# A change to a kernel

A Trainium2 kernel in raw Bass. Each change is traced through the code before it is run; then its result is given, and at the end why.

## The inputs

From the reference program:

~~~python
D_MODEL = 1024
BATCH = 1
SEQ = 256
DEPTH = 2
CHUNK = 64
N_MIXERS = 2
ROPE_THETA = 500000.0
EPS = 1e-6
A_HEADS = 16
A_KV_HEADS = 4
A_HEAD_DIM = 64
A_ROT = A_HEAD_DIM // 4
IDX_HEADS = 8
IDX_DIM = 64
IDX_ROT = IDX_DIM // 4
IDX_TOPK_MAX = 256
IDX_WEIGHT_SCALE = (IDX_HEADS ** -0.5) * (IDX_DIM ** -0.5)
A_QBLK = CHUNK
A_IN = A_HEADS * A_HEAD_DIM + 2 * A_KV_HEADS * A_HEAD_DIM + IDX_HEADS * IDX_DIM + IDX_DIM + IDX_HEADS
B_HEADS = 16
B_NOPE = 64
B_ROPE = 32
B_V = 64
B_Q_LORA = 384
B_KV_LORA = 256
B_QBLK = 128
B_IN = B_Q_LORA + B_KV_LORA + B_ROPE
D_FF = 4 * D_MODEL
N_A = (DEPTH + 1) // 2
N_B = DEPTH // 2
N_META = 16
POOL_WINDOWS = (2, 4, 8, 16)
N_POOL_GROUPS = len(POOL_WINDOWS)
POOL_GROUP = D_MODEL // N_POOL_GROUPS
DIFF_HEAD_DIM = 64
DIFF_HEADS = D_MODEL // (2 * DIFF_HEAD_DIM)
D_FF_2 = 256 * ((8 * D_MODEL // 3 + 255) // 256)
Q_BLOCK = 128
N_POOL_LAYERS = (DEPTH + 1) // 2
N_ATTN_LAYERS = DEPTH // 2
_drawn_inputs = setup_inputs
def setup_inputs(seed=0):
    out = dict(first_inputs(seed))
    for name, value in second_inputs(seed + 1).items():
        if name != "x":
            out[name + "_2"] = value
    return out
def setup_inputs(seed=0):
    import zlib
    import numpy as np
    out = dict(_drawn_inputs(seed))
    spreads = {}
    factors = {'b_q_norm': 8.0,
     'b_kv_norm': 8.0,
     'ffn_norm_post_2': 3.556,
     'mix_norm_post_2': 2.851,
     'attn_lambda_q1_2': 5.519,
     'attn_lambda_k1_2': 5.336,
     'attn_lambda_q2_2': 7.352,
     'attn_subln_2': 5.179}
    for name, (base, spread) in spreads.items():
        noise = np.random.default_rng([zlib.crc32(name.encode()), seed]).standard_normal(out[name].shape)
        drawn = base * np.exp(spread * noise) if base else spread * noise
        out[name] = __import__('jax').numpy.asarray(drawn.astype(out[name].dtype))
    for name, factor in factors.items():
        out[name] = (out[name] * factor).astype(out[name].dtype)
    return out
~~~

## The kernel

This version passes the check below. Parts that the changes do not touch are left out, as marked.

~~~python
from contextlib import ExitStack
import math
import numpy as np
import concourse.bass as bass
from concourse import mybir
F32 = mybir.dt.float32
F32R = mybir.dt.float32r
I32 = mybir.dt.int32
ACT = mybir.ActivationFunctionType
ALU = mybir.AluOpType
AX = mybir.AxisListType
ds = bass.ds
P = 128
D = 1024
# ... lines 15 to 18 left out
CHUNK = 64
# ... lines 20 to 52 left out
C_ID = 0
# ... lines 54 to 56 left out
C_RB = C_RA + P
C_CHUNK = C_RB + P
C_CAUSAL = C_CHUNK + 3 * P
C_ALL = C_CAUSAL + 2 * T2
# ... lines 61 to 68 left out
GAIN = {}
# ... lines 70 to 156 left out
        g.before = dict(read)
# ... lines 158 to 164 left out
def two_blocks_kernel(nc, A, consts, window, out):
# ... lines 166 to 168 left out
    with ctx:
# ... lines 170 to 186 left out
        X = place("x_state", [P, KD, T2])
# ... lines 188 to 194 left out
        cst = place("constants", [P, C_ALL])
# ... lines 196 to 202 left out
        tvar, tguess, tstep, trstd = (place(n, [P, 3]) for n in ("tokens_variance", "tokens_guess", "tokens_step",
# ... lines 204 to 213 left out
        rowsum = place("row_sums", [P, 4, 2])
        rowneg = place("row_neg_max", [P, 4, 2])
# ... lines 216 to 238 left out
        def alias(name, shape, dt=F32):
            t = place(name, shape, dt, offset=sub[0])
            sub[0] += 4 * int(np.prod(shape[1:]))
            assert sub[0] <= region_end, name
            return t
        Sm = [alias(f"scores{i}", [P, 2, T2]) for i in range(2)]
        Pr = [alias(f"probs{i}", [P, 2, T2]) for i in range(2)]
        PT = [alias(f"probs_T{i}", [P, 4, P]) for i in range(2)]
        O = alias("attn_out", [P, 2, D])
        per_layer = sub[0]
        qA = alias("a_q", [P, 8, SEQ])
        kA = alias("a_k", [P, 2, SEQ])
        vA = alias("a_v", [P, 2, KV_COLS])
        qiA = alias("a_qi", [P, 4, SEQ])
        kiA = alias("a_ki", [P, SEQ])
        wiF = alias("a_wi_features", [P, SEQ])
        wiA = alias("a_wi", [P, 2, IDX_HEADS])
        score = alias("a_score", [P, 2, SEQ])
        hide = alias("a_hide", [P, 2, SEQ], F32R)
        identA = alias("a_identity", [P, P], F32R)
        top8 = alias("a_top8", [P, 8])
        sub[0] = per_layer
# ... lines 261 to 266 stand in the diff
                   offset=region + (per_layer - region + 4 * B_HEADS * SEQ + LINE - 1) // LINE * LINE)
        OH = place("out_high", [P, KD, SEQ], F32R, offset=mixer + 64)
        sub[0] = per_layer
        qC = alias("c_q", [P, DIFF_HEADS, SEQ])
        kC = alias("c_k", [P, DIFF_HEADS, T2])
        vC = alias("c_v", [P, 3, D])
        ssC = alias("c_square_sums", [P, 2, DIFF_HEADS])
        vaC = alias("c_variance", [P, 2, DIFF_HEADS])
        guC = alias("c_guess", [P, 2, DIFF_HEADS])
        stC = alias("c_step", [P, 2, DIFF_HEADS])
        rsC = alias("c_rstd", [P, 2, DIFF_HEADS])
        identC = alias("c_identity", [P, P], F32R)
        maskC = alias("c_mask", [P, P], F32R)
        sub[0] = region
        Z = alias("pool_mixed", [P, 3, D])
# ... lines 282 to 285 left out
        meta_rows = alias("meta_rows", [META, D])
        vec_rows = [alias("vector_rows_a", [N_VEC_A, P]), alias("vector_rows_b", [N_VEC_B, P])]
        posi = alias("positions_int", [P, SEQ], I32)
        posf = alias("positions_float", [P, SEQ])
        ang = [alias(f"angle{i}", [P, SEQ]) for i in range(2)]
        turns = [alias(f"turns{i}", [P, SEQ]) for i in range(2)]
        half = [alias(f"half_sine{i}", [P, SEQ]) for i in range(2)]
        lrow = alias("lambda_rows", [P, 4, HD])
        lprod = alias("lambda_products", [P, 2, HD])
        xrows = F[:].rearrange("p k t -> p (k t)")[:, 0:2 * D].rearrange("p (i d) -> p i d", i=2)
        vF = F
        PIECES = [(i, h) for i in range(2) for h in range(DIFF_HEADS)]
# ... lines 298 to 302 left out
        ident = cst[:, C_ID:C_ID + P]
        rotA, rotB = cst[:, C_RA:C_RA + P], cst[:, C_RB:C_RB + P]
        acc = [ctx.enter_context(nc.psum_tensor(f"acc{i}", [P, 2, 512], F32)) for i in range(2)]
        sp = [ctx.enter_context(nc.psum_tensor(f"spare{i}", [P, 2, 512], F32)) for i in range(2)]
        normps = sp[1][:, 1]
        y_banks = [acc[0][:, 1], acc[1][:, 1], sp[0][:, 0], sp[0][:, 1]]
        x_banks = [sp[1][:, 0], acc[(G["ffn_down3"].u0 + KD) % 2][:, 0]]
        rstd2 = place("rstd_second", [P, T2], offset=region_end - 4 * T2)
        names = """x_in meta_in vec_in const_in window_in pos_in lambda_in w_landed0 w_landed1 w_high w_low w_used
            dve_evac act_evac ones_set ident_in gain_ready xrow_turned vec_turned x_ready post_sq sq_tile xg_high
# ... lines 313 to 319 stand in the diff
        block = ctx.enter_context(nc.Block())
        @block.sync
        def _(sp_):
            def load_chunk(c, src, it=None, per=0, parts=None):
                if c >= 2 or it is not None:
                    sp_.wait_ge(S["w_low"], at(c - 1, it, per))
                dst = raw[c % 2]
                if parts is None:
# ... lines 328 to 330 left out
                else:
                    k = src.shape[1]
                    wide = sum(n for _, n in parts)
# ... lines 334 to 409 left out
        def _(pool):
            pool.memset(ones[:], 1.0)
            pool.memset(eps[:], EPS).then_inc(S["ones_set"], 1)
            pool.wait_ge(S["ident_in"], 16)
            pool.wait_ge(S["const_in"], 16)
# ... lines 415 to 420 stand in the diff
            for h in range(B_HEADS):
                j, r = h // 4, h % 4 * B_ROPE
                pool.wait_ge(S["rope_done"], j + 1)
                pool.tensor_copy(qB[B_NOPE:B_QK, h, :], ta[(G["q_up"].u0 + j) % 2][r:r + B_ROPE, 1, 0:SEQ])\
# ... lines 425 to 428 left out
            pool.tensor_copy(identC[:], ident)
            pool.tensor_copy(maskC[:], cst[:, C_CAUSAL + META:C_CAUSAL + META + P]).then_inc(S["c_tables"], 1)
        @block.tensor
        def _(pe):
# ... lines 433 to 440 left out
            def three(dst, high_w, low_w, high, low, first, last):
                pe.matmul(dst, high_w, high, start=first, stop=False)
# ... lines 443 to 457 left out
            def keep_busy(bank, times, width=512):
                for _ in range(times):
                    pe.matmul(bank[:, 0:width], ones[:], cst[:, 0:width], start=True, stop=True)
            def short(tiles):
                pe.matmul(sp[0][:, 1, 0:SHORT], tiles[:, 0:P], tiles[:, 0:SHORT], start=True, stop=True)
            def wide(g, j, T0, T, ready=None, it=None, per=0, tiles=None, between=None, beside=None, high=XH, low=XL):
# ... lines 464 to 466 left out
                for k in range(KD):
                    if ready is not None and ready[k] is not None:
                        pe.wait_ge(*ready[k])
                    for m in range(2):
                        if tiles is None:
# ... lines 472 to 476 left out
                        if between is not None and k == 0 and m == 0:
                            between()
                    if beside is not None:
                        beside(k)
                ins.then_inc(S["w_used"], 1)
            def sum_tiles(T):
                first = n.get("sq_tile")
                n.add("sq_tile", 2)
                def beside(k):
                    if k < 2:
                        keep_busy(sp[0][:, 0], 1 + k, 256)
                    if k in (3, 5):
                        pe.wait_ge(S["sq_tile"], first + (k - 1) // 2)
                        for t in (k - 3, k - 2):
                            pe.matmul(normps[:, 0:T], ones[:], squares[:, t, 0:T], start=t == 0, stop=False)
                return beside
# ... lines 493 to 501 left out
            def oT_waits():
                waits = [None] * KD
                waits[0] = (S["oT_ready"], n.add("oT_ready", 4))
# ... lines 505 to 510 left out
            def down(g, T, K, chunks):
                kc = K // chunks
                def unit(j, it=None):
                    u = g.u0 + j
                    wait_unit(g, j, it, 2)
                    opening = it is None and j == 0
# ... lines 517 to 543 left out
            def up(g, T0, T, groups, outputs, idle, norm_sum=None, but=0):
                begin(g, but)
                keep_busy(sp[0][:, 0], idle)
                wide(g, 0, T0, T, xg_waits(groups), beside=None if norm_sum else sum_tiles(T))
                if norm_sum is None:
# ... lines 549 to 568 left out
            def turn_v(g, tiles, token_tiles, src=vF):
# ... lines 570 to 572 left out
                for t0, nt in token_tiles:
                    for first in range(0, tiles, 4):
                        if q >= 4:
                            pe.wait_ge(S["v_ready"], done + q - 3)
                        for m in range(first, min(first + 4, tiles)):
                            ins = pe.transpose(sp[(q // 2) % 2][0:nt, q % 2, (m - first) * P:(m - first + 1) * P],
                                               src[:, m, t0:t0 + nt], ident)
# ... lines 580 to 582 left out
            def turn_values(half, units, banks):
                pe.wait_ge(S["dve_evac"], G["qkv"].r0 + units)
                for bank, (t0, nt) in zip(banks, TOKENS):
                    for m in range(4):
                        ins = pe.transpose(bank[0:nt, m * P:(m + 1) * P], vF[:, 4 * half + m, t0:t0 + nt], ident)
                    ins.then_inc(S["v_turned"], 1)
# ... lines 589 to 595 stand in the diff
                    for c, (q, k) in enumerate(scores(*pieces[p])):
# ... lines 597 to 606 stand in the diff
                    ins.then_inc(S["s_full"], 1)
                def turn_probs(p):
                    pe.wait_ge(S[probs_by], n.add(probs_by))
                    if p >= 2:
                        pe.wait_ge(S["pt_ready"], t0 + p - 1)
                    for slot, (c, k0, nk) in enumerate(prob_tiles(pieces[p][0])):
                        ins = pe.transpose(acc[0][0:nk, p % 2, slot * P:(slot + 1) * P], Pr[p % 2][:, c, k0:k0 + nk],
                                           ident)
                    ins.then_inc(S["pt_full"], 1)
                def make_out(p):
                    pe.wait_ge(S["pt_ready"], t0 + p + 1)
                    if p >= 2:
                        pe.wait_ge(S["o_read"], o0 + p - 1)
                    tiles = prob_tiles(pieces[p][0])
                    for slot, (c, k0, nk) in enumerate(tiles):
                        v = values(*pieces[p], c, k0 // P, nk)
                        w = v.shape[1]
                        first = slot == 0 or tiles[slot - 1][0] != c
                        last = slot == len(tiles) - 1 or tiles[slot + 1][0] != c
                        ins = pe.matmul(acc[1][:, p % 2, c * w:(c + 1) * w], PT[p % 2][0:nk, slot, :], v,
                                        start=first, stop=last)
                    ins.then_inc(S["o_full"], 1)
                N = len(pieces)
                make_scores(0)
                for p in range(N + 2):
                    if p == 1:
# ... lines 633 to 639 stand in the diff
                        make_scores(p + 1)
                    if 1 <= p <= N:
                        if p <= len(idle):
                            keep_busy(acc[0][:, (p - 1) % 2], idle[p - 1], P)
# ... lines 644 to 646 left out
                n.add("s_read", N)
                n.add("pt_ready", N)
                n.add("o_read", N)
            def turn_out(signal, value):
                pe.wait_ge(S[signal], value)
                for i in range(2):
                    for half in range(2):
                        for k in range(4):
                            ins = pe.transpose(sp[i][:, half, k * P:(k + 1) * P],
                                               O[:, i, (4 * half + k) * P:(4 * half + k + 1) * P], ident)
                        ins.then_inc(S["o_turned"], 1)
            pe.wait_ge(S["ident_in"], 16)
            pe.wait_ge(S["x_in"], 32)
            for i in range(2):
                for halfk in range(2):
                    for k in range(4):
                        ins = pe.transpose(acc[i][:, halfk, k * P:(k + 1) * P],
                                           xrows[:, i, (4 * halfk + k) * P:(4 * halfk + k + 1) * P], ident)
# ... lines 665 to 667 left out
            for j, rows_ in enumerate((N_VEC_A, N_VEC_B)):
                pe.transpose(sp[1][:, j, 0:rows_], vec_rows[j][:, :], ident[0:rows_, 0:rows_])
            for k in range(KD):
                ins = pe.transpose(sp[0][:, 0, k * META:(k + 1) * META], meta_rows[:, k * P:(k + 1) * P],
                                   ident[0:META, 0:META])
# ... lines 673 to 693 left out
            for i in range(2):
                ins = pe.transpose(sp[1][:, 0, i * IDX_HEADS:(i + 1) * IDX_HEADS],
                                   wiF[0:IDX_HEADS, i * P:(i + 1) * P], ident[0:IDX_HEADS, 0:IDX_HEADS])
            ins.then_inc(S["wi_turned"], 1)
            keep_busy(acc[1][:, 0], 7)
            pe.wait_ge(S["q_ready"], n.add("q_ready"))
# ... lines 700 to 715 left out
            begin(G["a_out"])
            attention([(i, m) for i in range(2) for m in range(8)],
                      lambda i, m: [(qA[c * HD:(c + 1) * HD, m, i * P:(i + 1) * P],
                                     kA[c * HD:(c + 1) * HD, m // 4, 0:(i + 1) * P]) for c in range(2)],
# ... lines 720 to 726 stand in the diff
            for j in range(4):
                wide(g, j, META, SEQ, oT_waits() if j == 0 else None, high=OH, low=OL)
                if j == 0:
                    short(OH[:, 0])
# ... lines 731 to 746 left out
            wide(g, 2, META, SEQ, tiles=latent_and_key, beside=sum_queries)
            def latent_unit(g, j, first, KK, weights):
                u = g.u0 + j
                for t, part in enumerate(weights):
                    dst = acc[u % 2][:, t // 2, t % 2 * SEQ:(t % 2 + 1) * SEQ]
                    for k in range(KK):
                        ins = three(dst, part(whi, k), part(wlo, k), LH[:, first + k, :], LL[:, first + k, :],
# ... lines 754 to 767 left out
            for j in range(4):
# ... lines 769 to 773 left out
                def tile(first, step, c=c):
                    return lambda w, k: w[slot(c)][:, first + k * step:first + k * step + P]
# ... lines 776 to 784 left out
            def turn_four(first, banks):
                pe.wait_ge(S["act_evac"], g.r0 + first // 2 + 2)
                for i in range(2):
                    for m in range(4):
                        ins = pe.transpose(banks[i][:, m * P:(m + 1) * P], vF[:, first + m, i * P:(i + 1) * P], ident)
# ... lines 790 to 810 left out
            pe.wait_ge(S["kr_spread"], 1)
            begin(G["b_out"])
            attention([(i, m) for m in range(8) for i in range(2)],
                      lambda i, m: [(qB[0:B_QK, 2 * m + c, i * P:(i + 1) * P],
# ... lines 815 to 821 stand in the diff
            for j in range(4):
                wide(g, j, META, SEQ, oT_waits() if j == 0 else None, high=OH, low=OL)
                if j == 0:
                    short(OH[:, 0])
# ... lines 826 to 833 left out
            for q in range(4):
                pe.wait_ge(S["xg_ready"], n.add("xg_ready", 1 if q else 2))
                for i, (t0, nt, _, _) in enumerate(BANDS):
                    if q == 3 and i == 2:
                        pe.wait_ge(S["sq_read"], n.add("sq_read"))
                        for b, (s0, _, _, _) in enumerate(BANDS):
# ... lines 840 to 855 left out
            for j, bank in enumerate((acc[0], sp[0], acc[1], acc[0])):
# ... lines 857 to 860 left out
                for m in range(2):
                    o, ch = j % 2 * BAND, j * 256 + m * P
                    for i, (_, nt, c0, nc_) in enumerate(BANDS):
# ... lines 864 to 866 left out
                ins.then_inc(S["pool_full"], 1)
# ... lines 868 to 875 left out
            wide(g, 0, 0, T2, xg_waits(FINE), beside=sum_tiles(T2))
# ... lines 877 to 881 left out
            def make_scores(p):
                i, h = PIECES[p]
                nk = key_count(i)
                if p >= 2:
                    pe.wait_ge(S["c_exp"], p - 1)
                for c in range(2):
                    r = slice(c * HD, (c + 1) * HD)
                    pe.matmul(sp[p % 2][:, c, 0:nk], qC[r, h, i * P:(i + 1) * P], kC[r, h, 0:nk], start=True, stop=False)
                for c in range(2):
                    ins = pe.matmul(sp[p % 2][:, c, nk - P:nk], identC[:], maskC[:], start=False, stop=True)
                ins.then_inc(S["c_full"], 1)
            def turn_probs(p):
                i, h = PIECES[p]
                pe.wait_ge(S["c_joined"], p + 1)
                if p >= 2:
                    pe.wait_ge(S["c_probs"], p - 1)
                for t, (k0, nk) in enumerate(key_tiles(i)):
                    ins = pe.transpose(acc[0][0:nk, p % 2, t * P:(t + 1) * P], Pr[p % 2][:, 0, k0:k0 + nk], ident)
                ins.then_inc(S["c_turned"], 1)
            def make_out(p):
                i, h = PIECES[p]
                pe.wait_ge(S["c_probs"], p + 1)
                if p >= 2:
                    pe.wait_ge(S["c_kept"], p - 1)
# ... lines 906 to 909 left out
                ins.then_inc(S["c_out"], 1)
            def turn_block(b, i, halves_):
                pe.wait_ge(S["o_all"], b + 1)
                for half in halves_:
# ... lines 914 to 916 left out
                    ins.then_inc(S["o_turned"], 1)
            pe.wait_ge(S["v_ready"], n.add("v_ready", 3))
            pe.wait_ge(S["c_tables"], 1)
# ... lines 920 to 926 left out
            for p in range(N):
                if p + 2 < N:
                    make_scores(p + 2)
                else:
                    pe.wait_ge(S["c_probs"], p - 1)
# ... lines 932 to 983 left out
        def _(act):
            n = Counts()
            def link(ins):
                ins.then_inc(S["act_step"], 1)
                act.wait_ge(S["act_step"], n.add("act_step"))
# ... lines 989 to 1000 left out
            def high_parts(a, b, gcol, T0, T, src):
                for k in range(a, b):
                    ins = act.activation(XH[:, k, 0:T], src[:, k, T0:T0 + T], ACT.Identity,
                                         scale=gain[:, gcol + k:gcol + k + 1])
                ins.then_inc(S["xg_high"], 1)
            def make_squares(a, b, T0, T, width, src, made="sq_made"):
                act.activation(squares[:, a:b, 0:T], src[:, a:b, T0:T0 + T], ACT.Square,
                               scale=width ** -0.5).then_inc(S[made], 1)
# ... lines 1009 to 1028 left out
            def root(T):
                act.wait_ge(S["norm_sum"], n.add("norm_sum"))
                act.activation(guess[:, 0:T], normps[:, 0:T], ACT.Ln, bias=eps[:]).then_inc(S["log_made"], 1)
                act.wait_ge(S["log_made"], n.add("log_made"))
                act.activation(guess[:, 0:T], guess[:, 0:T], ACT.Exp, scale=-0.5).then_inc(S["guess_made"], 1)
            def mlp(layer, gcol):
# ... lines 1035 to 1061 left out
                def unit(j, it=None):
# ... lines 1063 to 1067 left out
                    if gcol is not None:
                        dst = XH[:, j, 0:SEQ] if it is None else XH[:, ds(it * 2 + j, 1), 0:SEQ]
                        src = X[:, j, META:] if it is None else X[:, ds(it * 2 + j, 1), META:]
                        sc = gain[:, gcol + j:gcol + j + 1] if it is None else gain[:, ds(it * 2 + gcol + j, 1)]
                        act.activation(dst, src, ACT.Identity, scale=sc).then_inc(S["xg_high"], 1)
                    par = (sq0 + j + 1) % 2
                    src = X[:, j:j + 1, META:] if it is None else X[:, ds(it * 2 + j, 1), META:]
                    act.activation(sq[par][:, 0:1, 0:SEQ], src, ACT.Square, scale=D ** -0.5).then_inc(S["sq_made"], 1)
                    if last and gcol is not None:
# ... lines 1077 to 1083 left out
            def post_unit(g, j, dst, bank, gcols, T, sq0, it=None, per=0, last=False):
# ... lines 1085 to 1089 left out
                act.activation(to[:, 0:len(dst), 0:T], bank[:, 0:len(dst), 0:T], ACT.Square,
                               scale=D ** -0.5).then_inc(S["post_sq"], 1)
                for m, (d, gc) in enumerate(zip(dst, gcols)):
                    ins = act.activation(d, bank[:, m, 0:T], ACT.Identity, scale=gc)
                ins.then_inc(S["act_evac"], 1)
            def ffn(i, T0, T):
                g = G[f"ffn_up{i}"]
                def pair(j, it=None, first=False, last=False):
                    if first:
                        root(T)
                    split(g.c0 + j + 2, it, 2)
                    if first:
# ... lines 1102 to 1108 left out
                    dst = HH[:, h:h + 2 * r] if it is None else HH[:, ds(it * 2 * r + h, 2 * r)]
# ... lines 1110 to 1113 left out
                pair(0, first=True)
# ... lines 1115 to 1120 left out
                def unit(j, it=None):
# ... lines 1122 to 1124 left out
                    dst = F[:, j, T0:T0 + T] if it is None else F[:, ds(it * 2 + j, 1), T0:T0 + T]
                    gc = gain[:, gcol:gcol + 1] if it is None else gain[:, ds(it * 2 + gcol, 1)]
# ... lines 1127 to 1135 left out
            def tokens_root(sums, count):
                act.wait_ge(S["norm_sum"], n.add("norm_sum"))
                act.activation(tguess[:, 0:count], sums, ACT.Ln, bias=eps[:]).then_inc(S["log_made"], 1)
                act.wait_ge(S["log_made"], n.add("log_made"))
                act.activation(tguess[:, 0:count], tguess[:, 0:count], ACT.Exp, scale=-0.5).then_inc(S["guess_made"], 1)
            def copy_v(dst):
# ... lines 1142 to 1148 stand in the diff
                    if p >= 2:
# ... lines 1150 to 1157 stand in the diff
                    if p >= 2:
                        act.wait_ge(S["o_full"], o0 + p - 1)
                    for k0, k1, rows_ in slots(pieces[p][0]):
                        ins = act.activation(PT[p % 2][0:rows_, k0:k1, :], acc[0][0:rows_, p % 2, k0 * P:k1 * P]
                                             .rearrange("p (k t) -> p k t", t=P), ACT.Copy)
                    ins.then_inc(S["pt_ready"], 1)
                N = len(pieces)
                for p in range(N + 3):
                    if 2 <= p < N + 2:
                        turned(p - 2)
                    if p < N:
                        exps(p)
                    if outs and p >= 3:
                        outs(p - 3, *pieces[p - 3])
                n.add("s_read", N)
                n.add("pt_full", N)
                n.add("o_full", N)
            def out_high(dst_, gcol=None):
                for i in range(2):
                    for half_ in range(2):
                        act.wait_ge(S["o_turned"], n.add("o_turned"))
                        dst = dst_[:, 4 * half_:4 * half_ + 4, i * P:(i + 1) * P]
                        src = sp[i][:, half_, :].rearrange("p (k t) -> p k t", k=4)
                        if gcol is None:
                            ins = act.activation(dst, src, ACT.Copy)
                        else:
                            ins = act.activation(dst, src, ACT.Identity, scale=gain[:, gcol:gcol + 1])
                        ins.then_inc(S["oT_high"], 1)
            act.dma_start(posi[:], A["positions"].rearrange("a t -> (a t)").partition_broadcast(P))\
                .then_inc(S["pos_in"], 16)
            act.dma_start(cst[:, 0:C_RA], consts[:, 0:C_RA]).then_inc(S["ident_in"], 16)
            for rows_, table in zip(vec_rows, (VEC_A, VEC_B)):
                a = 0
                for name, k in table:
# ... lines 1192 to 1198 left out
            act.dma_start(cst[:, C_RA:], consts[:, C_RA:]).then_inc(S["const_in"], 16)
# ... lines 1200 to 1202 left out
            for r, (sn, hf) in enumerate(((sinA, half[0]), (sinB, half[1]))):
                act.wait_ge(S["angle_ready"], r + 1)
                act.activation(sn[:], ang[r][:], ACT.Sin)
                act.activation(hf[:], ang[r][:], ACT.Sin, scale=0.5).then_inc(S["half_ready"], 1)
# ... lines 1207 to 1212 left out
            act.activation(lam[:, 2:4], lam[:, 0:2], ACT.Exp).then_inc(S["lam_exp"], 1)
# ... lines 1214 to 1218 left out
            for q in range(8):
                act.wait_ge(S["idx_full"], q + 1)
                if q >= 2:
                    act.wait_ge(S["idx_read"], q - 1)
# ... lines 1223 to 1229 stand in the diff
            g = G["b_in"]
            root(SEQ)
            def latent_high(a, b, gcol):
                for k in range(a, b):
                    ins = act.activation(LH[:, k, :], F[:, k, 0:SEQ], ACT.Identity, scale=gain[:, gcol + k:gcol + k + 1])
# ... lines 1235 to 1269 left out
            for j in range(4):
# ... lines 1271 to 1277 left out
                act.activation(kB[0:B_NOPE, 4 * j + 1:4 * j + 4:2, :],
                               acc[u % 2][B_NOPE:P, 0, :].rearrange("p (h t) -> p h t", t=SEQ), ACT.Copy)\
                    .then_inc(S["act_evac"], 1)
                if j == 2:
                    split(g.c0 + 4)
# ... lines 1283 to 1289 stand in the diff
            mlp(1, None)
            act.wait_ge(S["w_used"], G["mlp_down1"].c0 + 2 * KD)
            for i in range(2):
                act.dma_start(band[i][:], window[:, i * 2 * BAND:(i + 1) * 2 * BAND]).then_inc(S["window_in"], 16)
# ... lines 1294 to 1304 left out
            act.activation(Z[:, 0, 0:512], acc[0][:, 0, :], ACT.Identity, scale=trstd[:, 0:1])
            act.activation(Z[0:LAST, 2, 0:512], sp[0][0:LAST, 0, :], ACT.Identity, scale=trstd[0:LAST, 2:3])\
                .then_inc(S["z_act"], 1)
            act.wait_ge(S["w_used"], g.c0 + 1)
            act.activation(Z[:, 0, 512:D], acc[1][:, 0, :], ACT.Identity, scale=trstd[:, 0:1]).then_inc(S["z_act"], 1)
            for j, bank in enumerate((acc[0], sp[0], acc[1], acc[0])):
                act.wait_ge(S["pool_full"], j + 1)
                if j == 3:
                    for m in range(2):
                        ins = act.activation(sqlast[:, m, :], bank[:, m, 0:T2], ACT.Square,
                                             scale=lastpool[:, m:m + 1], bias=lastpool[:, 2 + m:3 + m])
# ... lines 1316 to 1318 left out
                for m in range(2):
                    k = 2 * j + m
                    ins = act.activation(ta[j % 2][:, m, :], bank[:, m, 0:T2], ACT.Identity,
                                         scale=gain[:, GAIN["pool_scale_2"] + k:GAIN["pool_scale_2"] + k + 1],
                                         bias=gain[:, GAIN["pool_b_2"] + k:GAIN["pool_b_2"] + k + 1])
                ins.then_inc(S["act_evac"], 1)
                if j < 3:
# ... lines 1326 to 1328 left out
                    act.activation(sq[par][:], ta[j % 2][:], ACT.Square, scale=D ** -0.5).then_inc(S["sq_made"], 1)
# ... lines 1330 to 1340 left out
            copy_v([(bank[0:nt], vC[0:nt, i, 0:512])
                    for i, (bank, (_, nt)) in enumerate(zip([sp[0][:, 0], sp[0][:, 1], sp[1][:, 0]], TOKENS))])
            def exps(p):
                act.wait_ge(S["c_max"], p + 1)
                if p >= 2:
                    act.wait_ge(S["c_turned"], p - 1)
                nk = key_count(PIECES[p][0])
                for c in range(2):
                    ins = act.activation(Pr[p % 2][:, c, 0:nk], sp[p % 2][:, c, 0:nk], ACT.Exp,
                                         bias=rowneg[:, p % 4, c:c + 1], accum_out=rowsum[:, p % 4, c:c + 1])
                ins.then_inc(S["c_exp"], 1)
            def keep_out(p):
                i, h = PIECES[p]
                act.wait_ge(S["c_out"], p + 1)
                if p:
                    act.wait_ge(S["c_kept"], p)
                act.activation(O[:, i, h * P:(h + 1) * P], acc[1][:, p % 2, 0:P], ACT.Identity,
                               scale=rowinv[:, p % 4, 0:1])
                act.activation(ta[0][:, 0, 0:P], acc[1][:, p % 2, 0:P], ACT.Square, scale=rowinv[:, p % 4, 0:1],
                               accum_out=ssC[:, i, h:h + 1]).then_inc(S["c_kept"], 1)
            def block_guess(b):
                i, h0, h1 = NORMED[b]
                act.wait_ge(S["c_var"], b + 1)
                link(act.activation(guC[:, i, h0:h1], vaC[:, i, h0:h1], ACT.Ln))
                act.activation(guC[:, i, h0:h1], guC[:, i, h0:h1], ACT.Exp, scale=-0.5).then_inc(S["c_guess"], 1)
            def high_half(i, half_):
                act.wait_ge(S["o_turned"], n.add("o_turned"))
                act.activation(XH[:, 4 * half_:4 * half_ + 4, i * P:(i + 1) * P],
                               sp[i][:, half_, :].rearrange("p (k t) -> p k t", k=4), ACT.Identity,
                               scale=gain[:, GAIN["attn_subln_2"]:GAIN["attn_subln_2"] + 1]).then_inc(S["oT_high"], 1)
# ... lines 1371 to 1406 left out
        def _(dve):
# ... lines 1408 to 1410 left out
            def link(ins):
                ins.then_inc(S["dve_step"], 1)
                dve.wait_ge(S["dve_step"], n.add("dve_step"))
# ... lines 1414 to 1527 left out
            def mlp(layer, gcol):
# ... lines 1529 to 1588 left out
                if gcol is not None:
                    n.add("xg_high", KD)
            def post_norm(T0, T, gcol):
                for q, (a, b) in enumerate(FINE):
                    t = ta[q % 2][:, 0:b - a, 0:T]
                    link(dve.tensor_tensor(t, F[:, a:b, T0:T0 + T], across(rstd[:, 0:T], b - a), ALU.mult))
                    x = X[:, a:b, T0:T0 + T]
# ... lines 1596 to 1601 left out
            def ffn(i, T0, T, gcol=None):
                g = G[f"ffn_up{i}"]
                def pair(j, it=None, first=False, last=False):
                    z, e, q, a = (v[:, :, 0:T] for v in (ta[0], tb[0], ta[1], tb[1]))
                    if first:
# ... lines 1607 to 1621 left out
                    where = slice(h, h + 2 * r) if it is None else ds(it * 2 * r + h, 2 * r)
# ... lines 1623 to 1629 left out
                pair(0, first=True)
# ... lines 1631 to 1653 left out
                    unit(j)
                n.add("squares", KD - 1)
                n.add("post_sq", KD)
                if i < 3:
# ... lines 1658 to 1664 stand in the diff
                    nk = keys(i)
                    s = (sp if mask(i) is None else Sm)[p % 2][:, :, 0:nk]
                    dve.wait_ge(S["s_full"], s0 + p + 1)
                    if mask(i) is not None:
                        if p >= 2:
# ... lines 1670 to 1676 stand in the diff
                        scores(p)
                        if beside_scores:
                            beside_scores(p)
                    if combine and 1 <= p <= N:
                        combine(p - 1, e0)
                    if outs and p >= 3:
                        outs(p - 3, *pieces[p - 3], o0)
                n.add("s_full", N)
                n.add("exp_done", N)
                n.add("o_full", N)
            def outs_of(heads):
                def outs(p, i, m, o0):
                    link(dve.reciprocal(rowinv[:, p % 4], rowsum[:, p % 4]))
                    dve.wait_ge(S["o_full"], o0 + p + 1)
                    dst = heads(O[:, i, :], m)
                    src = acc[1][:, p % 2, 0:2 * HD].rearrange("p (c d) -> p c d", c=2)
                    dve.tensor_tensor(dst, src, rowinv[:, p % 4].unsqueeze(2).to_broadcast([P, 2, HD]), ALU.mult)\
                        .then_inc(S["o_read"], 1)
                return outs
            def out_low(high, low, gcol=None):
                for i in range(2):
                    for half_ in range(2):
                        dve.wait_ge(S["oT_high"], n.add("oT_high"))
                        dst = (slice(None), slice(4 * half_, 4 * half_ + 4), slice(i * P, (i + 1) * P))
                        src = sp[i][:, half_, :].rearrange("p (k t) -> p k t", k=4)
                        if gcol is None:
# ... lines 1703 to 1706 left out
                        ins.then_inc(S["oT_ready"], 1)
            dve.wait_ge(S["pos_in"], 16)
            link(dve.tensor_copy(posf[:], posi[:]))
            dve.wait_ge(S["ident_in"], 16)
            for r, col in enumerate((C_INVA, C_INVB)):
                t = turns[r]
                link(dve.tensor_scalar(ang[r][:], posf[:], cst[:, col:col + 1], None, ALU.mult))
                link(dve.tensor_scalar(t[:], ang[r][:], 1 / (2 * math.pi), ROUND, ALU.mult, ALU.add))
                link(dve.tensor_scalar(t[:], t[:], ROUND, None, ALU.subtract))
                for part in TURN_PARTS:
                    link(dve.scalar_tensor_tensor(ang[r][:], t[:], -part, ang[r][:], ALU.mult, ALU.add))
                dve.tensor_scalar(ang[r][:], ang[r][:], 3.1415925, -3.1415925, ALU.min, ALU.max)\
                    .then_inc(S["angle_ready"], 1)
            for i in range(2):
                for h in range(2):
                    dve.wait_ge(S["xrow_turned"], 2 * i + h + 1)
                    dve.tensor_copy(X[:, 4 * h:4 * h + 4, META + i * P:META + (i + 1) * P],
# ... lines 1724 to 1728 left out
            dve.tensor_copy(X[:, :, 0:META], sp[0][:, 0, 0:KD * META].rearrange("p (k t) -> p k t", k=KD))
# ... lines 1730 to 1733 left out
            for r, (hf, cs) in enumerate(((half[0], cosA), (half[1], cosB))):
                dve.wait_ge(S["half_ready"], r + 1)
                link(dve.scalar_tensor_tensor(cs[:], hf[:], -2.0, hf[:], ALU.mult, ALU.mult))
                link(dve.tensor_scalar(cs[:], cs[:], 1.0, None, ALU.add))
            dve.wait_ge(S["lambda_in"], 64)
            for q in range(2):
                link(dve.tensor_tensor(lprod[:, q], lrow[:, 2 * q], lrow[:, 2 * q + 1], ALU.mult))
            dve.tensor_reduce(lam[:, 0:2], lprod[:], AX.X, ALU.add).then_inc(S["lam_ready"], 1)
            post = GAIN["ffn_norm_post_2"]
            link(dve.tensor_scalar(gain[:, post:post + 4 * KD], gain[:, post:post + 4 * KD], 0.5, None, ALU.mult))
            pb, ps_, sub_ = GAIN["pool_b_2"], GAIN["pool_scale_2"], GAIN["attn_subln_2"]
            link(dve.tensor_tensor(gain[:, pb:pb + KD], gain[:, pb:pb + KD], gain[:, ps_:ps_ + KD], ALU.mult))
            for q, col in enumerate((ps_, pb)):
                link(dve.tensor_scalar(lastpool[:, 2 * q:2 * q + 2], gain[:, col + KD - 2:col + KD], D ** -0.5, None,
# ... lines 1748 to 1771 left out
                    rope(j - 1, P, tiles, cosA, sinA, dst, "q_ready" if j == 8 else None)
            for q in range(8):
                i, m = q // 4, q % 4
                nk = (i + 1) * P
# ... lines 1776 to 1795 left out
            def hide_rest(i):
                dve.tensor_scalar(hide[:, i, 0:(i + 1) * P], score[:, i, 0:(i + 1) * P], TAKEN / 2, NEG,
                                  ALU.is_gt, ALU.mult).then_inc(S["hide_ready"], 1)
            def second_block(p):
# ... lines 1800 to 1803 left out
                if p == 7:
                    dve.wait_ge(S["hide_ready"], 2)
            take_eight(0, TOPK // 8)
            hide_rest(0)
            pieces = [(i, m) for m in range(8) for i in range(2)]
            def beside(o, m):
# ... lines 1810 to 1813 left out
            attention([(i, m) for i in range(2) for m in range(8)], lambda i: 1.0, lambda i: (i + 1) * P,
                      lambda i: hide[:, i, 0:(i + 1) * P].bitcast(F32) if i else None, outs_of(four_apart),
                      beside_scores=second_block)
# ... lines 1817 to 1843 left out
            link(dve.tensor_scalar(tvar[:, 0:2], normps[:, 0:2], EPS, None, ALU.add))
            dve.wait_ge(S["guess_made"], n.add("guess_made"))
            newton(trstd[:, 0:2], tguess[:, 0:2], tvar[:, 0:2], tstep[:, 0:2])
            link(dve.tensor_scalar(trstd[:, 0:2], trstd[:, 0:2], B_SCALE, None, ALU.mult))
# ... lines 1848 to 1870 left out
            for j in range(4):
                unit_wait(g, j)
                dve.tensor_copy(kB[0:B_NOPE, 4 * j:4 * j + 4:2, :],
                                acc[(g.u0 + j) % 2][0:B_NOPE, 0, :].rearrange("p (h t) -> p h t", t=SEQ))\
                    .then_inc(S["k_low"], 1)
                if j < 3:
# ... lines 1877 to 1884 stand in the diff
            mlp(1, None)
            variance(SEQ)
            refine(rstd, SEQ)
            def normed(dst, gcol, T0, T, k):
                return dve.scalar_tensor_tensor(dst, X[:, k, T0:T0 + T], gain[:, gcol + k:gcol + k + 1], rstd[:, 0:T],
                                                ALU.mult, ALU.mult)
            PRE = GAIN["ffn_norm_pre_2"]
            for q, (a, b) in enumerate(FINE):
                for k in range(a, b):
                    ins = normed(X[:, k, META:], GAIN["final_norm"], META, SEQ, k)
# ... lines 1895 to 1904 left out
            link(dve.tensor_scalar(tvar[:], sp[1][:, 0, 0:3], EPS, None, ALU.add))
            dve.wait_ge(S["guess_made"], n.add("guess_made"))
            newton(trstd[:], tguess[:], tvar[:], tstep[:], "tok_ready")
            g = G["pool"]
            dve.wait_ge(S["z_full"], 1)
            dve.tensor_scalar(Z[:, 1, 0:512], acc[0][:, 1, :], trstd[:, 1:2], None, ALU.mult).then_inc(S["z_dve"], 1)
            dve.wait_ge(S["w_used"], g.c0 + 1)
            dve.tensor_scalar(Z[:, 1, 512:D], acc[1][:, 1, :], trstd[:, 1:2], None, ALU.mult)
            dve.tensor_scalar(Z[0:LAST, 2, 512:D], sp[0][0:LAST, 1, :], trstd[0:LAST, 2:3], None, ALU.mult)\
# ... lines 1914 to 1948 left out
            def maxima(p):
                dve.wait_ge(S["c_full"], p + 1)
                dve.tensor_reduce(rowneg[:, p % 4], sp[p % 2][:, :, 0:key_count(PIECES[p][0])], AX.X, ALU.max,
                                  negate=True).then_inc(S["c_max"], 1)
            def join_maps(p):
                dve.wait_ge(S["c_exp"], p + 1)
                if p >= 4:
                    dve.wait_ge(S["c_kept"], p - 3)
                inv, nk = rowinv[:, p % 4], key_count(PIECES[p][0])
# ... lines 1958 to 1961 left out
                dve.scalar_tensor_tensor(a, b, inv[:, 1:2], a, ALU.mult, ALU.add).then_inc(S["c_joined"], 1)
            def copy_probs(p):
                dve.wait_ge(S["c_turned"], p + 1)
                if p >= 2:
                    dve.wait_ge(S["c_out"], p - 1)
# ... lines 1967 to 1970 left out
                ins.then_inc(S["c_probs"], 1)
            def block_variance(b):
                i, h0, h1 = NORMED[b]
                dve.wait_ge(S["c_kept"], DIFF_HEADS * i + h1)
                dve.tensor_scalar(vaC[:, i, h0:h1], ssC[:, i, h0:h1], 1 / (2 * HD), EPS, ALU.mult, ALU.add)\
                    .then_inc(S["c_var"], 1)
            def block_norm(b):
                i, h0, h1 = NORMED[b]
                dve.wait_ge(S["c_guess"], b + 1)
                newton(*(v[:, i, h0:h1] for v in (rsC, guC, vaC, stC)))
                o = O[:, i, h0 * P:h1 * P].rearrange("p (h d) -> p h d", d=P)
                dve.tensor_tensor(o, o, rsC[:, i, h0:h1].unsqueeze(2).to_broadcast([P, h1 - h0, P]), ALU.mult)\
                    .then_inc(S["o_all"], 1)
            def low_half(i, half_):
                dve.wait_ge(S["oT_high"], n.add("oT_high"))
                dst = (slice(None), slice(4 * half_, 4 * half_ + 4), slice(i * P, (i + 1) * P))
                dve.scalar_tensor_tensor(XL[dst], sp[i][:, half_, :].rearrange("p (k t) -> p k t", k=4),
                                         gain[:, GAIN["attn_subln_2"]:GAIN["attn_subln_2"] + 1],
                                         XH[dst].bitcast(F32), ALU.mult, ALU.subtract).then_inc(S["oT_ready"], 1)
# ... lines 1990 to 2056 left out
~~~

## The check

Each version is built for the chip and then run in the instruction-level simulator with its race detector on. The run must end, and the outputs must be finite and agree with the reference within bounds. A version can fail by a data race, a semaphore race, a deadlock, NaN or inf, wrong values, a read of memory that it has not written, or a refusal by the build. The simulator fills memory that was never written with NaN and refuses most reads of bytes that still belong to an earlier tile.

## Change 1, to the kernel above

~~~diff
--- before.py
+++ after.py
@@ -261,6 +261,8 @@
         qB = alias("b_q", [P, B_HEADS, SEQ])
         kB = alias("b_k", [P, B_HEADS, SEQ])
         vB = alias("b_v", [P, 2, D])
+        identB = alias("b_identity", [P, P], F32R)
+        maskB = alias("b_mask", [P, CHUNK], F32R)
         LL = place("latent_low", [P, KQL + KKV, SEQ], F32R, offset=region)
         LH = place("latent_high", [P, KQL + KKV, SEQ], F32R, offset=per_layer - 4 * 2 * D)
         OL = place("out_low", [P, KD, SEQ], F32R,
@@ -313,7 +315,7 @@
             xg_ready sq_made sq_read norm_sum log_made guess_made dve_step act_step hid_high hid_ready
             gate_silu rope_turned kr_ready kr_spread q_raw rope_done q_spread k_low angle_ready half_ready lam_ready lam_exp v_turned tables_ready hide_ready
             v_ready wi_in wi_turned wi_ready idx_full idx_relu idx_read s_full s_read exp_done probs_ready
-            pt_full pt_ready o_full o_read o_all o_turned oT_high oT_ready q_ready c_tables c_full c_max c_exp c_joined c_turned c_probs c_out c_kept c_var c_guess pool_full
+            pt_full pt_ready o_full o_read o_all o_turned oT_high oT_ready q_ready b_tables c_tables c_full c_max c_exp c_joined c_turned c_probs c_out c_kept c_var c_guess pool_full
             tok_ready z_full z_act z_dve y_kept
                         end_rstd end_turned x_rows y_rows out_done""".split()
         S = {n: sem(n) for n in names}
@@ -415,6 +417,9 @@
             pool.tensor_copy(identA[:], ident).then_inc(S["tables_ready"], 1)
             pool.wait_ge(S["tables_ready"], 1)
             pool.wait_ge(S["kr_ready"], 1)
+            pool.tensor_copy(identB[:], ident)
+            pool.tensor_copy(maskB[:], cst[:, C_CHUNK + CHUNK:C_CHUNK + P]).then_inc(S["b_tables"], 1)
+            pool.wait_ge(S["b_tables"], 1)
             for h in range(1, B_HEADS):
                 ins = pool.tensor_copy(kB[B_NOPE:B_QK, h, :], kB[B_NOPE:B_QK, 0, :])
             ins.then_inc(S["kr_spread"], 1)
@@ -589,7 +594,7 @@
             def attention(pieces, scores, prob_tiles, values, probs_by, idle=(), early=0, values_in=0, mask=None):
                 s0, t0, o0, e0 = n.get("s_read"), n.get("pt_ready"), n.get("o_read"), n.get("exp_done")
                 def masked(p):
-                    return mask is not None and pieces[p][0] == 0
+                    return mask is not None and pieces[p][0] in mask[3]
                 def make_scores(p):
                     if p >= 2:
                         pe.wait_ge(*((S["exp_done"], e0 + p - 1) if masked(p - 2) else (S["s_read"], s0 + p - 1)))
@@ -597,10 +602,11 @@
                         ins = pe.matmul(sp[p % 2][:, c, 0:k.shape[1]], q, k, start=True, stop=not masked(p))
                     if not masked(p):
                         ins.then_inc(S["s_full"], 1)
-                    elif p >= 2:
+                    elif p >= 2 or mask[4]:
                         add_mask(p)
                 def add_mask(p):
-                    ready, one, table, a, b = mask
+                    ready, one, table, spans, _ = mask
+                    a, b = spans[pieces[p][0]]
                     pe.wait_ge(*ready)
                     for c in range(2):
                         ins = pe.matmul(sp[p % 2][:, c, a:b], one, table, start=False, stop=True)
@@ -633,7 +639,7 @@
                         keep_busy(acc[0][:, 1], early, 256)
                         if values_in:
                             pe.wait_ge(S["v_ready"], n.add("v_ready", values_in))
-                        if mask:
+                        if mask and not mask[4]:
                             add_mask(0)
                             add_mask(1)
                     if p + 1 < N:
@@ -720,7 +726,7 @@
                       halves,
                       lambda i, m, c, kt, nk: vA[:, kt, (2 * (m // 4) + c) * HD:(2 * (m // 4) + c + 1) * HD],
                       "exp_done", [4, 4] + [1] * 6, 16,
-                      mask=((S["hide_ready"], 1), identA[:], hide[:, 0, 0:P], 0, P))
+                      mask=((S["hide_ready"], 1), identA[:], hide[:, 0, 0:P], {0: (0, P)}, False))
             turn_out("o_read", n.get("o_read"))
             keep_busy(acc[0][:, 0], 2)
             g = G["a_out"]
@@ -815,7 +821,8 @@
                                      kB[0:B_QK, 2 * m + c, 0:(i + 1) * P]) for c in range(2)],
                       halves,
                       lambda i, m, c, kt, nk: vB[:, kt, (2 * m + c) * B_V:(2 * m + c + 1) * B_V],
-                      "exp_done", values_in=2)
+                      "exp_done", values_in=2,
+                      mask=((S["b_tables"], 1), identB[:], maskB[:], {i: (i * P + CHUNK, (i + 1) * P) for i in range(2)}, True))
             turn_out("o_read", n.get("o_read"))
             keep_busy(acc[0][:, 0], 2)
             g = G["b_out"]
@@ -1142,7 +1149,7 @@
                 for q, (pieces, d) in enumerate(dst):
                     act.wait_ge(S["v_turned"], n.add("v_turned"))
                     act.activation(d, pieces, ACT.Copy).then_inc(S["v_ready"], 1)
-            def attention(pieces, keys, slots, outs, first=None):
+            def attention(pieces, keys, slots, outs, direct=(), scale=lambda i: 1.0):
                 s0, t0, o0 = n.get("s_read"), n.get("pt_full"), n.get("o_full")
                 def exps(p):
                     act.wait_ge(S["s_read"], s0 + p + 1)
@@ -1150,8 +1157,8 @@
                         act.wait_ge(S["pt_full"], t0 + p - 1)
                     nk = keys(pieces[p][0])
                     for c in range(2):
-                        ins = act.activation(Pr[p % 2][:, c, 0:nk], (first if first and pieces[p][0] == 0 else Sm)[p % 2][:, c, 0:nk], ACT.Exp,
-                                             bias=rowneg[:, p % 4, c:c + 1], accum_out=rowsum[:, p % 4, c:c + 1])
+                        ins = act.activation(Pr[p % 2][:, c, 0:nk], (sp if pieces[p][0] in direct else Sm)[p % 2][:, c, 0:nk], ACT.Exp,
+                                             scale=scale(pieces[p][0]), bias=rowneg[:, p % 4, c:c + 1], accum_out=rowsum[:, p % 4, c:c + 1])
                     ins.then_inc(S["exp_done"], 1)
                 def turned(p):
                     act.wait_ge(S["pt_full"], t0 + p + 1)
@@ -1223,7 +1230,7 @@
                 nk = (q // 4 + 1) * P
                 act.activation(Sm[q % 2][:, :, 0:nk], sp[q % 2][:, :, 0:nk], ACT.Relu).then_inc(S["idx_relu"], 1)
             attention([(i, m) for i in range(2) for m in range(8)], lambda i: (i + 1) * P,
-                      lambda i: [(0, 2 * (i + 1), P)], None, sp)
+                      lambda i: [(0, 2 * (i + 1), P)], None, (0,))
             out_high(OH)
             residual(G["a_out"], GAIN["mlp_norm"], G["mlp_up0"].c0 + 1)
             mlp(0, GAIN["attn_norm"] + KD)
@@ -1283,7 +1290,7 @@
                     copy_v([(sp[1][:, i, :], vB[:, i, 0:512]) for i in range(2)])
             copy_v([(acc[(g.u0 + 2) % 2][:, i, :], vB[:, i, 512:D]) for i in range(2)])
             attention([(i, m) for m in range(8) for i in range(2)], lambda i: (i + 1) * P,
-                      lambda i: [(0, 2 * (i + 1), P)], None)
+                      lambda i: [(0, 2 * (i + 1), P)], None, (0, 1), lambda i: trstd[:, i:i + 1])
             out_high(OH)
             split(G["b_out"].c0 + 1)
             residual(G["b_out"], GAIN["mlp_norm"] + KD, G["mlp_up1"].c0 + 1)
@@ -1658,7 +1665,7 @@
                     variance(T)
                     refine(rstd, T)
                     post_norm(T0, T, gcol=gcol)
-            def attention(pieces, scale, keys, mask, outs, combine=None, beside_scores=None):
+            def attention(pieces, scale, keys, mask, outs, combine=None, beside_scores=None, factor=None):
                 s0, e0, o0 = n.get("s_full"), n.get("exp_done"), n.get("o_full")
                 def scores(p):
                     i = pieces[p][0]
@@ -1670,7 +1677,11 @@
                             dve.wait_ge(S["exp_done"], e0 + p - 1)
                         link(dve.scalar_tensor_tensor(s, sp[p % 2][:, :, 0:nk], scale(i), across(mask(i), 2), ALU.mult,
                                                       ALU.add))
-                    dve.tensor_reduce(rowneg[:, p % 4], s, AX.X, ALU.max, negate=True).then_inc(S["s_read"], 1)
+                    ins = dve.tensor_reduce(rowneg[:, p % 4], s, AX.X, ALU.max, negate=True)
+                    if factor is not None:
+                        link(ins)
+                        ins = dve.tensor_scalar(rowneg[:, p % 4], rowneg[:, p % 4], factor(i), None, ALU.mult)
+                    ins.then_inc(S["s_read"], 1)
                 N = len(pieces)
                 for p in range(N + 3):
                     if p < N:
@@ -1877,8 +1888,8 @@
                     split(g.c0 + j + 2)
                 if j == 0:
                     rope_query(3)
-            attention(pieces, lambda i: trstd[:, i:i + 1], lambda i: (i + 1) * P,
-                      lambda i: cst[:, C_CHUNK + i * P:C_CHUNK + i * P + (i + 1) * P], outs_of(beside))
+            attention(pieces, None, lambda i: (i + 1) * P, lambda i: None, outs_of(beside),
+                      factor=lambda i: trstd[:, i:i + 1])
             out_low(OH, OL)
             split(G["b_out"].c0 + 1)
             residual(G["b_out"], GAIN["mlp_norm"] + KD, G["mlp_up1"].c0 + 1)
~~~

### Trace

1. The diff, hunk by hunk.
- Tiles: `identB` [P,128] and `maskB` [P,64], F32R, aliased after `vB`.
- Names: a semaphore `b_tables`.
- Pool: after `kr_ready`, two copies, an increment and a wait.
- PE `attention`: `mask` carries a span dictionary and an "at once" flag. A passes `{0: (0, P)}, False`; B passes two spans and `True`.
- ACT `attention`: `direct` and `scale` replace `first`. B reads `sp` for both i, scaled by `trstd[:, i:i+1]`.
- DVE `attention`: `factor` multiplies `rowneg`. B passes `mask` None, so the write to `Sm` goes.

2. Space. `Sm` takes 2 × 2176 B, `Pr` 4352, `PT` 4096 and `O` 8192, so `per_layer` is 20992 past the start of these aliases, if they start at the region. `qB` and `kB` take 16384 each and `vB` 8192, so `identB` begins at 61952 and `maskB` ends at 62720. Growth is 768 B. `region_end` is left out, so the total cannot be formed.

3. Who else uses those bytes? The A tiles end near `per_layer` + 23 KiB and the C tiles near 30 KiB, both below `identB` at 40 KiB. `LL` and `LH` lie below `per_layer`, and `OL` begins just after `qB`, 8 KiB long. `OH` is at `mixer + 64`, an unseen base, but it is written after `turn_out`, which waits for every `o_read`. MLP hidden tiles may share the region. The layer 0 reads precede the `b_in` work on PE, and the Pool copies stand behind `pool.wait_ge(S["kr_ready"], 1)`. Layer 1 hidden writes come after the attention. No conflict shows.

4. Are the tables complete when PE reads them? Pool waited for `ident_in` and `const_in` at its start, so `ident` and `cst` have landed. Only the `maskB` copy increments `b_tables`. Could a Q7 core still be writing `identB`? By the Trainium skill (GPSIMD Engine Reference), each core reaches its share of an instruction after finishing its share of the previous one, and completion needs all eight. The increment therefore covers both copies. PE waits for `b_tables` >= 1 in `add_mask`. One increment exists, and Pool's own wait consumes nothing.

5. Mask contents. The old slices were `cst` columns 0..127 of the chunk table for i=0 and 128..383 for i=1. With CHUNK 64, queries 0..63 of block 0 must not see keys 64..127, and queries 128..191 must not see keys 192..255. All other keys below the block's end are visible. Both hidden patterns are rows 0..63 against one 64-column span. The new spans are (64,128) and (192,256), and `maskB` is columns 64..127 of the first table. Widths are 64 on both sides. `identB.T @ maskB` gives the mask in the same rows. The table's constants are built in unseen lines, but its name and CHUNK agree with this pattern.

6. PSUM bits. `make_scores(p)` writes `sp[p % 2][:, c, 0:nk]` with start=True, and c selects one 2 KiB bank. Then `add_mask` uses start=False on a subset of the columns just written. By the Trainium skill (PSUM), the bit is set there and the value is added. The c=1 start clears only its own bank. With `mask[4]` True the add follows at once for p=0 and p=1, and the p == 1 block skips a second add. In A, `masked` is still i == 0, the span is (0,128), and pieces 0 and 1 still get their late add. Each piece increments `s_full` once.

7. Reuse of `sp`. ACT now reads `sp` for all 16 pieces. Could PE overwrite piece 0's scores under the exp? For p=2, `masked(0)` is true and the wait is `exp_done` >= e0+1, so exps(0) has ended. For p=15 it is e0+14, so exps(13) has ended. DVE's reduction of the piece precedes `s_read`, which the exp waits on, so the two readers do not meet in a bank. Each conflict is ordered.

8. Deadlock? At iteration p PE waits for exps(p-1) before `make_scores(p+1)`. exps(p-1) needs `s_read` of p-1, whose scores were issued two pieces earlier, and `pt_full` through turn_probs(p-3), from an earlier iteration. turned(p-3) needs make_out(p-5). Nothing needed lies ahead of PE's wait. At the end p+1 < N stops the score waits.

9. Removed DVE wait. The old masked path waited for `exp_done` >= e0+p-1, which also protected `rowsum` in `outs`, where the reciprocal stands before the `o_full` wait. Does outs(p-3) now read an unwritten sum? At p=3, `s_full` for piece 3 exists only after PE waited for exps(1), so exps(0) is complete. At p=15 PE waited for exps(13), and outs(12) is covered. At p=16, outs(13) rests on that same exps(13). For p=17 and 18 the earlier `exp_done` wait gave exactly the same last value, so coverage is unchanged; the preceding `o_full` waits carry it further, though the PE lines in between are left out. The removed wait is replaced by the PE path at equal strength.

10. `rowneg`. The reduction writes `rowneg[:, p % 4]`, `link` waits for its completion, and the multiply rewrites it in place before incrementing `s_read`. That closes the same-engine hazard the Trainium skill (VectorE) warns of. Overwriting slot p % 4 needs exps(p-4) done, and `s_full` for p implies exps(p-2). `rowsum[p % 4]` is rewritten by exps(p) after `s_read` of p, behind outs(p-4) in DVE order with its reciprocal linked.

11. Arithmetic. Old: exp(t·raw + mask − max). New: exp(t·(raw + mask) − t·max(raw + mask)), with t = `trstd[:, i]` positive. Visible columns are equal. Hidden ones gain t·mask instead of mask; t includes `B_SCALE`, about 0.1. Is the penalty still enough? The constant is unseen, but a usual large negative stays far below exp's range after a tenfold cut, and every row keeps visible keys. The F32R product by one or zero leaves visible entries at zero.

12. Operands. ACTIVATE takes [P,1] pointers for scale and bias, and `trstd` was written and linked by DVE before `s_read`. DVE's `tensor_scalar` takes a [P,1] pointer in SBUF. Pool touches only SBUF. In DVE attention `scale` None is never called, because `mask(i)` is None. A's default `scale` of 1.0 on ACT is unchanged arithmetic.

13. Weighing. The riskiest new access is ACT's direct read of `sp`, closed by PE's `exp_done` wait at e0+p-1. Next is the `rowsum` read, closed through `s_full`. Remaining doubt is the unseen region end and mask constant. The forecast is that the check passes.

Verdict before the run: it passes the check (chance of passing: 87 in 100).

### Result

The version passed the check. It also gave the right result on a Trainium2 chip.

## Why change 1 passed

A near version failed with a data race:

~~~text
RaceCondition: Serialization hazard (Pool instruction with Q7 core 4 reading SBUF partitions 64-79 then Pool instruction with Q7 core 0 reading SBUF partitions 64-79): the earlier instruction is Pool instruction #9 and engine Pool is only synchronized with Pool instructions through #7 when the current instruction issues; two Q7 cores both reading, or both writing, the same 16 SBUF partitions at the same time can corrupt data and hang the Pool engine (seen on trn2 hardware). Make the Pool engine wait for the earlier instruction's completion before it issues the current one.
Earlier instruction:
[cut]
~~~

From that version to this one:

~~~diff
--- before.py
+++ after.py
@@ -420,4 +420,5 @@
             pool.tensor_copy(identB[:], ident)
             pool.tensor_copy(maskB[:], cst[:, C_CHUNK + CHUNK:C_CHUNK + P]).then_inc(S["b_tables"], 1)
+            pool.wait_ge(S["b_tables"], 1)
             for h in range(1, B_HEADS):
                 ins = pool.tensor_copy(kB[B_NOPE:B_QK, h, :], kB[B_NOPE:B_QK, 0, :])
~~~

The easiest place to break is Pool's queue. The two new copies, into `identB[:]` and `maskB[:]`, start at partition 0, so Q7 core 4 reads partitions 64-79. The next instruction reads `kB[B_NOPE:B_QK, 0, :]`, which starts at partition 64, so core 0 reads partitions 64-79. Consecutive Pool instructions are no barrier between cores, as the Trainium skill (GPSIMD Engine Reference) states. That cores are counted from the operand's start partition is a settled fact. The message gives the deciding rule: two cores both reading the same 16 partitions can corrupt data and hang Pool.

The near version lacks only `pool.wait_ge(S["b_tables"], 1)`. Its message names core 4 then core 0 on partitions 64-79, with Pool synchronized only through #7. #9 is likely the `maskB` copy and the current instruction the first `kB` copy. With the wait, the `maskB` copy has completed before the `kB` copies issue. Each core finishes its `identB` share before its `maskB` share, so that copy is covered too.

The new PSUM reads hold separately: PE waits for `exp_done` at `e0 + p - 1` before it reuses `sp[p % 2]`.

The trace in hindsight. The forecast was right. Steps 6 to 10 close the `sp`, `rowsum` and `rowneg` risks and carry it. The gap is in step 4: it shows that both tables are complete for PE, and notes that "Pool's own wait consumes nothing", but never asks what that wait orders. The overlap of a copy starting at partition 0 with one starting at 64 went unexamined, so step 13 ranks another access as the riskiest. Steps 2, 3, 5, 9 and 11 rested partly on left-out lines: the region end, the base of `OH`, the mask table and its constant, and PE's loop tail. The pass settles for the simulator that the space, the mask pattern and the mask's size suffice. The correct result on the chip agrees.

To carry over. When Pool copies are added beside others whose operands start at a different partition, count the Q7 cores from each operand's start and find a completion wait between any two instructions in which different cores read the same 16 partitions.
